# A change to a kernel

A Trainium2 kernel in raw Bass. Each change is traced through the code before it is run; then its result is given, and at the end why.

## The inputs

From the reference program:

~~~python
D_MODEL = 1024
BATCH = 1
SEQ = 512
DEPTH = 2
HEAD_DIM = 64
ROPE_DIMS = HEAD_DIM // 4
ROPE_THETA = 500000.0
Q_BLOCK = 128
CONV_W = 3
CONV_WIDTH = 512
DIFF_HEADS = 4
DIFF_V_DIM = 2 * HEAD_DIM
NSA_HEADS = 8
NSA_GROUPS = 2
NSA_HPG = NSA_HEADS // NSA_GROUPS
CMP_BLOCK = 32
CMP_STRIDE = 16
SEL_BLOCK = 64
SEL_TOPK = 16
N_LOCAL_SEL = 2
WINDOW = 512
PHI_HIDDEN = 128
BRANCH_WIDTH = 512
N_BRANCHES = 3
D_FF = 2816
ALPHA = (2 * DEPTH) ** 0.25
BETA = (8 * DEPTH) ** -0.25
LN_EPS = 1e-5
NEG = -1e30
BIG = 1e30
COL_SIZES = (CONV_WIDTH, CONV_WIDTH, CONV_WIDTH,
             DIFF_HEADS * 2 * HEAD_DIM, DIFF_HEADS * 2 * HEAD_DIM, DIFF_HEADS * DIFF_V_DIM,
             NSA_HEADS * HEAD_DIM, 6 * NSA_GROUPS * HEAD_DIM, N_BRANCHES * NSA_HEADS,
             N_BRANCHES * D_MODEL)
D_IN = sum(COL_SIZES)
SPLIT_POINTS = tuple(int(c) for c in np.cumsum(COL_SIZES)[:-1])
GRID_W = 64
CTX_LEN = 256
EPS = 1e-6
NEG_2 = -1e30
FOURIER_WIDTH = D_MODEL // 2
NA_KH = 8
def setup_inputs(seed=0):
    out = dict(first_inputs(seed))
    for name, value in second_inputs(seed + 1).items():
        if name != "x":
            out[name + "_2"] = value
    return out
def setup_inputs(seed=0):
    import zlib
    import numpy as np
    out = dict(_drawn_inputs(seed))
    spreads = {}
    factors = {'diff_lambda': 6.265,
     'diff_subln': 8.0,
     'nsa_cmp_pos': 7.435,
     'ffn_conv_b': 5.475,
     'ada_b_2': 2.976,
     'norm1_g_2': 8.0,
     'norm2_g_2': 6.324,
     'ev_q_norm_2': 8.0,
     'ev_k_norm_2': 8.0,
     'ev_sink_2': 8.0,
     'od_q_norm_2': 8.0,
     'od_k_norm_2': 8.0,
     'od_rel_bias_2': 25.041}
    for name, (base, spread) in spreads.items():
        noise = np.random.default_rng([zlib.crc32(name.encode()), seed]).standard_normal(out[name].shape)
        drawn = base * np.exp(spread * noise) if base else spread * noise
        out[name] = __import__('jax').numpy.asarray(drawn.astype(out[name].dtype))
    for name, factor in factors.items():
        out[name] = (out[name] * factor).astype(out[name].dtype)
    return out
~~~

## The kernel

This version passes the check below. Parts that the changes do not touch are left out, as marked.

~~~python
import math
from contextlib import ExitStack
import numpy as np
import concourse.bass as bass
from concourse import mybir
F32 = mybir.dt.float32
F32R = mybir.dt.float32r
ALU = mybir.AluOpType
ACT = mybir.ActivationFunctionType
AX = mybir.AxisListType
P = 128
D = 1024
S = 512
# ... lines 14 to 18 left out
PW = 2048
# ... lines 20 to 26 left out
def panel_plan():
    plan = []
    def kcols(w, cols):
        a = w[:, cols]
        k = a.shape[0] // P
        return a.reshape(k, P, a.shape[1]).transpose(1, 0, 2).reshape(P, -1)
    def add(tag, width, fn):
        plan.append((tag, width, fn))
    ada = [(l, q) for l in range(DEPTH) for q in range(48)]
    def add_ada(n=1):
        for _ in range(n):
# ... lines 38 to 44 left out
        for part, c0 in (("dq", 1536), ("dk", 2048), ("dv", 2560)):
# ... lines 46 to 118 left out
    def ffn(l):
        for part, (j0, j1) in enumerate(PARTS):
            for j in range(j0, j1):
                add((("gu", j), l), 2048, lambda i, l=l, j=j: kcols(np.concatenate(
                    [i["ffn_w_gate_2"][l][:, j * P:j * P + P], i["ffn_w_up_2"][l][:, j * P:j * P + P]], axis=1),
                    np.arange(256)))
            for m in range(8 if part < 2 else 7):
                n = P if m < 6 or part < 2 else 2 * P
# ... lines 127 to 136 stand in the diff
    f = np.float32
    p = np.arange(P)
    out = {}
    out["ident"] = np.eye(P, dtype=f)
    out["tri"] = np.concatenate([np.zeros((P, 3 * P), f), np.where(p[None, :] > p[:, None], f(NEG), f(0))], axis=1).astype(f)
    inv = (f(500000.0) ** (-np.arange(0, 16, 2, dtype=f) / f(16))).astype(f)
# ... lines 143 to 158 left out
    after = np.where(p[None, :] <= p[:, None], f(0), f(NEG)).astype(f)
# ... lines 160 to 180 left out
        both = np.stack([cl * z, -sl * z], axis=0).astype(f)
        both = both.reshape(2, n // P, P, n).transpose(2, 0, 1, 3).reshape(P, -1)
# ... lines 183 to 186 left out
    p, rows = np.arange(P), np.arange(8)
# ... lines 188 to 195 left out
        c0 = np.clip(qc - 8, 0, 48)[:, None]
        near = (kc[None, :] >= c0) & (kc[None, :] < c0 + 16)
        b = rel[:, kr[None, :] - qr[:, None] + 7, np.clip(kc[None, :] - qc[:, None] + 15, 0, 30)]
        out.append(np.where(near[None], b, np.float32(NEG)))
    return np.concatenate(out, axis=2)
def offsets(pairs):
    out, at = {}, 0
# ... lines 203 to 241 left out
    def __init__(self, ap):
        self.ap = ap
        self.free = []
class Ring:
    def __init__(self, banks):
        self.banks = banks
        self.n = 0
    def next(self):
        b = self.banks[self.n % len(self.banks)]
        self.n += 1
        return b
# ... lines 253 to 257 left out
class Lane:
    def __init__(self, sem):
        self.sem = sem
        self.after = {}
    def begin(self, eng):
        self.eng, self.n, self.seen = eng, 0, {}
    def wait_ge(self, sem, value):
        if value > self.seen.get(sem.name, 0):
            self.seen[sem.name] = value
            self.eng.wait_ge(sem, value)
# ... lines 268 to 273 left out
M0 = 17800
def build(nc, wts, cst1, cst2, big, par, crow, lamb, xin, xT, ctxT, relb, out):
# ... lines 276 to 282 left out
    with ctx:
        def sem(name):
            return ctx.enter_context(nc.semaphore(name))
        def buf(name, shape, off, dt=F32):
            n = int(np.prod(shape[1:]))
            assert off + n <= 53200 and off % 8 == 0, (name, off, n)
            return nc.alloc_sbuf_tensor_at(name, shape, dt, offset=BASE + 4 * off).ap()
        ps = ctx.enter_context(nc.psum_tensor("ps", [P, 8, 512], F32))
        banks = [Bank(ps[:, b, :]) for b in range(8)]
        lanes = {e: Lane(sem("done_" + e)) for e in ("pe", "act", "dve", "pool")}
        order = []
        def add(kind, **fields):
            u = Rec(fields, kind=kind, id=len(order))
            order.append(u)
            return u
        def PE(u):
            return "pe", u.id
        def ACT_(u):
            return "act", u.id
        def DVE(u):
            return "dve", u.id
        def POOL(u):
            return "pool", u.id
        def now(*which):
            return [(e, len(order) - 1) for e in which or ("pe", "act", "dve", "pool")]
        def at(token, less=0):
            where, n = token
            if where in lanes:
                return lanes[where].sem, lanes[where].after.get(n, 0) - less
            return token
        NRAW, NLT, NHL = 2, 2, 2
        RAW = [buf(f"raw{i}", [P, PW], i * PW) for i in range(NRAW)]
        LT = [buf(f"lt{i}", [P, 1024], 2 * PW + i * 1024) for i in range(NLT)]
# ... lines 316 to 334 left out
        def Q(name):
            a, w = poff[name]
            return PR[:, a:a + w]
# ... lines 338 to 344 left out
        small, turns, light, lows = [], [], [], []
        tick = [0]
        hook = {"gen": None, "rate": 12}
        def later(queue, wait, fn):
            queue.append((tick[0] + wait, fn))
        def run_later(queue, n=1 << 20, force=False):
            while queue and n and (force or queue[0][0] <= tick[0]):
                queue.pop(0)[1]()
                n -= 1
        def bg():
            if hook["gen"] is not None:
                try:
                    next(hook["gen"])
                except StopIteration:
                    hook["gen"] = None
        def finish_bg():
            while hook["gen"] is not None:
                bg()
                tick[0] += 1
                for queue in (turns, small, light):
                    run_later(queue, 1)
            run_later(turns, force=True)
        def step():
            tick[0] += 1
            run_later(turns, 1)
            run_later(lows, 1)
            run_later(small, 4)
            run_later(light, 1)
            if tick[0] * hook["rate"] // 12 > (tick[0] - 1) * hook["rate"] // 12:
                bg()
# ... lines 375 to 380 left out
        for n, (tag, w, _) in enumerate(plan):
# ... lines 382 to 441 left out
                def done(*tok):
                    slots[1][2][slot] = list(tok)
                    pump()
# ... lines 445 to 451 left out
                def done(*tok):
                    hl_free[h] = list(tok)
                    take_up(st["got"] + 2)
            p.done = done
            return p
        def dense(out_, sh, sl, mh, ml, first, last, end, x, weights=None, free=()):
            return PE(add("dense", out=out_, sh=sh, sl=sl, mh=mh, ml=ml, first=first, last=last, end=end,
                          weights=weights, x=list(x), free=list(free)))
        def split(src, h, l, came, free=()):
            return DVE(add("split", src=src, h=h, l=l, came=list(came), free=[t for t in free if t]))
        def evac(dst, src, came, func=None, scale=1.0, bias=0.0, free=()):
            return ACT_(add("evac", dst=dst, src=src, func=func or ACT.Copy, scale=scale, bias=bias, came=list(came), free=list(free)))
        def of_part(per_k, n0):
            return per_k[n0 >= S] if isinstance(per_k, tuple) else per_k
        def fm_chunk(p, m, nk, xh, xl, ns, ring, x=(), ready_=None):
# ... lines 467 to 502 left out
        def turn_blocks(b, srcs, came):
            return PE(add("turn_blocks", b=b.ap, srcs=srcs, eye=ident, came=list(came), free=b.free + [tab]))
        stored = [None]
        def fence(*extra, stores=True):
            w = now() + ([stored[0]] if stored[0] and stores else []) + list(extra)
            add("fence", all=w)
            return w
        sq = [0]
        def stat(n=1):
            a = sq[0] if sq[0] + n <= 248 else 0
            sq[0] = a + n
            return ST[:, a:a + n]
# ... lines 515 to 520 left out
        TOK = [(0, S)]
# ... lines 522 to 529 left out
        run_later(lows, force=True)
# ... lines 531 to 534 left out
        GR, AT = Ring(banks[0:3]), Ring(banks[5:7])
        FR = Ring(banks[0:7])
# ... lines 537 to 554 left out
        def mix(l):
# ... lines 556 to 558 left out
            MG = buf(f"mg{l}", [P, 8, S], z0 + 4096)
# ... lines 560 to 592 left out
                def turn():
                    b2 = GR.next()
                    u = add("rope", b=b2.ap, tmp=tmp, t1=t1, dst=dst, came=a, free=b2.free)
                    b2.free = tmp_free[0] = [DVE(u)]
                    rt[key] = DVE(u)
                    if then:
                        then(DVE(u))
# ... lines 600 to 660 left out
            SA = banks[3:5]
# ... lines 662 to 706 left out
                def s1():
                    causal_scores(DQ[:, h, i * P:i * P + P], DK[:, h, :], i, [rt["dq"], rt["dk"]], z)
                def weigh():
                    z["w"] = DVE(add("diff_weights", p0=z["p"][0], p1=z["p"][1], r=z["r"], inv=stat(2), c1=stat(), lam=LAM[:, 5:6],
                                     lam_t=lam_t, came=z["x"]))
# ... lines 712 to 722 left out
                    def scale():
                        z["o"] = DVE(add("diff_scale", o=OB[:, i, :], rs=rs, by=1.0 - LAM_INIT[l], came=[POOL(u), ACT_(u)]))
                    later(turns, 3, scale)
                    if i == 3:
                        def turn():
                            b2 = AT.next()
                            t = turn_blocks(b2, [OB[:, k, :] for k in range(4)], [z["o"]])
                            of[0] = [t]
                            y_t["b"] = evac(YB[:, h, :], b2.ap, [t], scale=Q(("sub", l)))
                            b2.free = [y_t["b"]]
# ... lines 733 to 736 left out
                def s1():
                    z["e"], w = room(256)
                    p = z["p"] = z["e"].ap[:, 0:8 * NCMP]
                    u = add("cmp_scores", s=ps[:, 3:5, 0:4 * NCMP], p=p, p_free=w, max=stat(8), came=[rt["nq"], cc_t[0]], free=SA[0].free,
                            parts=[(SA[g].ap[:, i * NCMP:i * NCMP + NCMP], NQ[g * 64:g * 64 + 64, c, i * P:i * P + P],
                                    KCP[g * 64:g * 64 + 64, 0:NCMP]) for i in range(4) for g in range(2)])
                    SA[0].free = [DVE(u)]
                    z["x"] = ACT_(u)
                def weigh():
                    z["w"] = DVE(add("cmp_weights", p=z["p"], sum=stat(8), inv=stat(8), s=stat(8),
                                     gate=NG[:, :, 3 * c:3 * c + 13:12].rearrange("p i g -> p g i"), ng=ng_t[0], came=z["x"]))
# ... lines 748 to 767 left out
                def s1():
                    causal_scores(NQ[:, c, i * P:i * P + P], KS[:, src, :], i, [rt["nq"], rt["ks"]], z)
                def weigh():
                    a = 3 * c + 1 + src
                    z["w"] = DVE(add("gated_weights", p=z["p"], r=z["r"], inv=stat(2), s=stat(2), gate=NG[:, i, a:a + 13:12],
                                     ng=ng_t[0], came=z["x"]))
# ... lines 774 to 814 left out
                def turn():
                    b2 = GR.next()
                    u = add("gate_turn", out=[b2.ap[:, i * 24:i * 24 + 24] for i in range(4)], g=[g[:, i * P:i * P + P] for i in range(4)],
                            eye=K("ident")[0:24, 0:24], came=a, free=b2.free)
                    ng_t[0] = evac(NG[:, :, :], b2.ap[:, 0:96].rearrange("p (i n) -> p i n", i=4), [PE(u)])
                    b2.free = [ng_t[0]]
                later(turns, 6, turn)
            KC, VC = MG[:, 0, :], MG[:, 1, :]
# ... lines 823 to 920 left out
        def layer_norm(l, which, tag, act_of, a_ks, xres, pieces, xkeep, piece_done=None):
# ... lines 922 to 994 left out
            if not last2:
                pg, pb_ = get((("lng", which), l), 1), get((("lnb", which), l), 1)
                for i in range(4):
                    def gain(i=i):
                        u = add("ln_gain", x=XT[:, i, :], g=pg.v[:, 0, :], b=pb_.v[:, 0, :], g_t=pg.w, b_t=pb_.w, came=turned_t[7])
                        if i == 3:
                            pg.done(DVE(u))
                            pb_.done(DVE(u))
                            add("load", dst=xkeep.rearrange("(i p) n -> p i n", p=P), src=XT[:, :, :], sem=s_xd, free=[DVE(u)])
# ... lines 1004 to 1031 left out
        HH = buf("hh", [P, 8, 768], M0 + 14336, F32R)
        HL = buf("hl", [P, 8, 768], M0 + 20480, F32R)
        SA = buf("sa", [P, 768], M0 + 32768)
        SQ = [buf("sq0", [P, 768], M0 + 34336), buf("sq1", [P, 768], M0 + 33536)]
        TT = [buf("tt0", [P, 768], M0 + 33536), buf("tt1", [P, 768], M0 + 34336)]
        GM = buf("gm", [P, 8, 2], M0 + 34304)
        BOTH = [(0, S), (S, 768)]
# ... lines 1039 to 1064 left out
        def early_tables(free):
            add("load", dst=CT2[:, P:], src=cst2[:, P:], sem=s_ct2, free=free)
        def early_piece(k1, t):
# ... lines 1068 to 1070 left out
            if k1 == 14:
                add("load", dst=XC[:, :, :], src=ctxT.rearrange("(k p) t -> p k t", p=P), sem=s_xc, free=[t])
# ... lines 1073 to 1080 left out
        early.update(tables=early_tables, piece=early_piece, sums=early_sums)
        def second():
            nonlocal tab
            tab, bigw = (s_ct2, 16), (s_big, 16)
            add("load", dst=BT[:, :], src=big, sem=s_big, free=now("pe", "act", "dve"))
# ... lines 1086 to 1092 left out
            def norm(l, which, both, grid=False):
# ... lines 1094 to 1097 left out
                td, hs = [None, None], ([], [])
# ... lines 1099 to 1106 left out
                def rows(j, k0, k1, rb):
# ... lines 1108 to 1121 left out
                def spread(j, d):
                    a, b = n[j]
                    sa_free[j] = [PE(add("spread", out=banks[6 + j].ap[:, 0:b - a], ones=K2("ones"), d=SA[:, a:b], came=d, free=banks[6 + j].free))]
                    return sa_free[j][0]
                if rs_t[0] is None:
                    rs_t[0] = root(0, banks[6])
                d0 = diagonal(0)
                rb = spread(0, d0)
                rows(0, 0, 2, rb)
                if both:
                    if rs_t[1] is None:
                        rs_t[1] = root(1, banks[7])
# ... lines 1134 to 1139 stand in the diff
                else:
                    rows(0, 2, 8, rb)
                rs_t[:] = [None, None]
                return hs
            def residual(b, mc, j, l, which, sums=True, grid=False):
                g0 = 16 if which == 1 else 40
                gate = MOD[:, l, g0 + mc, j:j + 1]
                u = add("residual", came=b.w, part=(by_column(b.ap), gate, by_row(XX[:, mc, :])) if grid else
                        (b.ap[:, 0:(S, C)[j]], gate, (XX, XC)[j][:, mc, :]))
                b.free = [DVE(u)]
# ... lines 1150 to 1158 stand in the diff
                if both and sums and ms[-1] == 7:
                    todo.sort(key=lambda x: (x[0] // 2, x[1]))
                for m, j in todo:
                    if both and sums and (ms[m], j) == (7, 1):
                        rs_t[0] = root(0, banks[6])
                    t = part(m, j)
                p.done(t)
            def ffn2(l, ns):
                both = len(ns) == 2
                h_ks = norm(l, 2, both)
# ... lines 1169 to 1173 left out
                for part, (j0, j1) in enumerate(PARTS):
                    prev = now("pe")[0]
                    g_ks = []
                    for j in range(j0, j1):
                        p = get((("gu", j), l), 8)
                        halves = both_chunks(p, 8, HH, HL, ns, FR, h_ks, j == 0)
# ... lines 1180 to 1189 left out
                    for m in range(8 if part < 2 else 7):
                        p = get((("wd", part, m), l), j1 - j0)
                        ms = [m] if m < 6 or part < 2 else [6, 7]
                        project(p, ms, j1 - j0, GH, GL, g_ks, l, 2, both, part == 2 and l == 0)
                        if part == 2 and l == 1:
                            add("load", dst=out[ms[0] * P:ms[-1] * P + P, :].rearrange("(k p) t -> p k t", p=P),
                                src=XX[:, ms[0]:ms[-1] + 1, :], sem=s_out, free=list(xr_t))
# ... lines 1197 to 1210 stand in the diff
                    if len(self.row) > 2:
                        self.turn(self.row.pop(0))
                def end(self):
                    self.scale(self.row[-1])
# ... lines 1215 to 1250 stand in the diff
                                    p.h[:, k, 0:width], p.l[:, k, 0:width], k == 0, k == 7, k == 7, [h_ks[0][k]],
                                    *((p.w, b.free) if k == 0 else ()))
                        step()
                for b in bs:
                    b.free_too = []
                return bs
            def attend(pairs, PB, PTB, sets, turn_banks, stages=((0, 0), (1, 1), (4, 5), (2, 3), (3, 4))):
# ... lines 1258 to 1260 left out
                def pair(n, it):
                    z = {}
                    w, nk = it["w"], it["w"] // P
                    j, jt = n % len(PB), n % len(PTB)
                    def s1():
                        b, c1 = SR2.next(), max(w, 512)
                        parts = [[(b.ap[:, g * c1 + o_:g * c1 + o_ + k[g].shape[-1]], it["q"][g], k[g]) for o_, k in it["k"]] for g in range(2)]
                        if w == 640:
                            a, e = parts
                            groups = [[a[0], e[3], a[1], e[4], *a[2:]], e[:3]]
                        else:
                            groups = [[x for two in zip(*parts) for x in two]]
                        z["r"], z["es"] = stat(2), stat(2)
                        u = add("pair_scores", p=[PB[j][:, g * w:g * w + w] for g in range(2)], s=[b.ap[:, g * c1:g * c1 + w] for g in range(2)], groups=groups,
                                plus=it["plus"](), least=it["least"], nb=stat(2), sum=z["r"], es=z["es"], sink=it["sink"],
# ... lines 1276 to 1283 left out
                    def s2():
                        z["t"] = []
                        free = ptf[jt]
                        for k0 in range(0, 2 * nk, 4):
# ... lines 1288 to 1290 left out
                            dst, src = PTB[jt][:, k0 * P:k1 * P], b.ap[:, 0:(k1 - k0) * P]
# ... lines 1292 to 1298 left out
                    def s3():
                        b, c0 = it["bank"], it["col"]
# ... lines 1301 to 1315 left out
            def score_set(members):
                b = Bank(ps[:, members[0]:members[-1] + 1, :].rearrange("p a n -> p (a n)"))
                b.free = sum((banks[a].free for a in members), [])
                return b
            nothing = lambda *_: None
            def even():
                h_ks = norm(0, 1, True)
                FT = buf("ft", [P, 4, 768], M0)
                QT = buf("eqt", [P, 4, 768], M0 + 3072)
                KT = buf("ekt", [P, 768], M0 + 6144)
                VT = buf("evt", [P, 6, P], M0 + 32000)
                NS = RS[:, 0, 0:8]
                AF = [[buf(f"af{i}", [P, 512], M0 + (34048, 34560, 19968)[i])[:, :] for i in range(3)],
                      [LT[0][:, 0:512], LT[0][:, 512:1024], LT[1][:, 0:512]]]
                OH, OL = buf("eoh", [P, 4, 768], M0 + 3072, F32R), buf("eol", [P, 4, 768], M0, F32R)
                ns_t = DVE(add("minus_sink", ns=NS, sink=Q("sink")))
                for q in range(2):
                    p = get((("ef", q), 0), 8)
                    for m, r in enumerate(both_chunks(p, 8, HH, HL, BOTH, FR, h_ks, q == 0)):
# ... lines 1335 to 1345 stand in the diff
                            v_t = evac(VT[:, i, :], b.ap[:, 128:256], [t])
                            b.free_too = [v_t]
                        def place_(b2, t2, q=q, i=i):
                            if q < 2:
                                last_t["q"] = evac(QT[:, 2 * q:2 * q + 2, i * P:i * P + P],
                                                   b2.ap[:, 0:256].rearrange("p (a n) -> p a n", a=2), [t2])
                            else:
                                last_t["q"] = evac(KT[:, i * P:i * P + P], b2.ap[:, 0:P], [t2])
                            return last_t["q"]
                        hd.push(b, t, i, 4 if q < 2 else 2, Q("evq") if q < 2 else Q("evk"), i < 4, place_, q < 2)
                def B(name):
                    a, w_ = boff[name]
# ... lines 1358 to 1370 left out
                def tokens(g):
                    y = 1 - g % 2
                    for j, (name, n, i0) in enumerate((("fl", 4, 0), ("fc", 2, 4))):
                        b, (n0, n1) = DR.next(), BOTH[j]
                        f = B(name).rearrange("p (s i n) -> p s i n", s=2, i=n)
                        for i in range(n):
                            z, c0 = (i0 + i) // 2, i % 2 * 256
# ... lines 1378 to 1388 left out
                PTB = [buf(f"ept{i}", [P, 1280], M0 + (6912, 32768)[i]) for i in range(2)]
                o_ks, pairs = ([None] * 4, [None] * 4), []
                win = K2("win")
                for c in range(4):
                    for i in range(6):
                        halves = [slice(g * 64, g * 64 + 64) for g in range(2)]
# ... lines 1395 to 1400 left out
                        def finish(b, t, c=c, n0=0 if i < 4 else 512, n=512 if i < 4 else 256):
                            o_ks[n0 > 0][c] = split(b.ap[:, 0:n], OH[:, c, n0:n0 + n], OL[:, c, n0:n0 + n], [t], [ft_read[c]])
                            assert ft_read[c]
                            return o_ks[n0 > 0][c]
                        pairs.append(dict(
                            w=w, q=[QT[pp, c, i * P:i * P + P] for pp in halves],
                            k=[(y * P, [KT[pp, j * P:j * P + P] for pp in halves]) for y, j in enumerate(blocks)],
                            plus=lambda w0=w0, w=w: [win[:, w0:w0 + w]] * 2, plus_t=[tab], scored=nothing,
                            least=[NS[:, h:h + 1] for h in (c, c + 4)], sink=[Q("sink")[:, h:h + 1] for h in (c, c + 4)],
                            came=[last_t["q"]], v=[[VT[:, j, g * 64:g * 64 + 64] for j in blocks] for g in range(2)],
                            v_t=[v_t], bank=banks[5], col=(i if i < 4 else i - 4) * P, first=i in (0, 4),
                            last=i in (3, 5), finish=finish))
# ... lines 1413 to 1424 left out
                            residual(b, 4 * q + m, j, 0, 1, False)
                    p.done(t)
                finish_bg()
                for b in banks[0:3]:
                    b.free = now("dve")
                for q in range(2):
# ... lines 1431 to 1520 stand in the diff
            ffn2(1, TOK)
        mix(0)
        ffn1(0)
        mix(1)
        ffn1(1)
        flush()
        second()
        def pe_program(T, pe):
            def matmul(*a, **kw):
                return T.matmul(*a, skip_group_check=True, **kw)
            for u in order:
# ... lines 1532 to 1584 left out
                elif kind == "diff_out":
                    for t in u.came:
                        pe.wait_ge(*at(t))
                    pe.wait_ge(*at(u.v_t))
# ... lines 1589 to 1685 left out
        def act_program(A, act):
            for u in order:
# ... lines 1688 to 1698 left out
                elif kind == "evac":
# ... lines 1700 to 1702 left out
                    if u.func == ACT.Copy and u.scale == 1.0:
                        A.activation(u.dst, u.src, ACT.Copy).then_inc(*act.inc())
                    else:
                        act.wait_ge(*prm)
                        A.activation(u.dst, u.src, u.func, scale=u.scale).then_inc(*act.inc())
# ... lines 1708 to 1796 left out
        def dve_program(V, dve):
# ... lines 1798 to 1815 left out
            for u in order:
# ... lines 1817 to 1876 left out
                elif kind == "cmp_scores":
                    dve.wait_ge(*at(PE(u)))
# ... lines 1879 to 1928 left out
                elif kind == "ln_scale":
                    dve.wait_ge(*dve.own())
                    V.bn_aggr(u.rs[:, 12:14], u.rs[:, 0:12]).then_inc(*dve.inc())
# ... lines 1932 to 1939 left out
                elif kind in ("ln_split", "ln_halves"):
                    dve.wait_ge(*at(ACT_(u)))
# ... lines 1942 to 1948 left out
                elif kind == "up_conv":
                    dve.wait_ge(*at(ACT_(u)))
                    stt(u.h[:, 1:], u.b[:, 0:S - 1], u.taps[:, 1:2], u.h[:, 1:], ALU.mult, ALU.add)
                    stt(u.h[:, 2:], u.b[:, 0:S - 2], u.taps[:, 0:1], u.h[:, 2:], ALU.mult, ALU.add)
                elif kind == "glu":
                    dve.wait_ge(*at(ACT_(u)))
# ... lines 1955 to 1986 left out
                elif kind == "head_squares":
                    dve.wait_ge(*at(ACT_(u)))
# ... lines 1989 to 2012 left out
                elif kind == "pair_scores":
                    dve.wait_ge(*at(PE(u)))
                    for t in u.plus_t + u.p_free:
                        dve.wait_ge(*at(t))
                    for g in range(2):
                        like = (lambda x: x.rearrange("p (a n) -> p a n", a=2)) if len(u.plus[g].shape) == 3 else (lambda x: x)
                        dve.wait_ge(*dve.own())
                        V.tensor_tensor_reduce(like(u.p[g]), like(u.s[g]), u.plus[g], -1.0, u.least[g], ALU.add, ALU.min,
                                               u.nb[:, g:g + 1]).then_inc(*dve.inc())
# ... lines 2022 to 2030 left out
                elif kind == "evac_dve":
# ... lines 2032 to 2035 left out
                    V.tensor_copy(u.dst, u.src).then_inc(*dve.inc())
                dve.after[u.id] = dve.n
        def pool_program(G, pool):
            def tt(o_, a, b, op):
                pool.wait_ge(*pool.own())
                G.tensor_tensor(o_, a, b, op).then_inc(*pool.inc())
            def ts(o_, a, s1, s2, op0, op1=None):
                pool.wait_ge(*pool.own())
                (G.tensor_scalar(o_, a, s1, s2, op0, op1) if op1 else G.tensor_scalar(o_, a, s1, s2, op0)).then_inc(*pool.inc())
            def inv_sqrt(o_, a):
                tt(o_, a, HALF.to_broadcast([P, a.shape[-1]]), ALU.pow)
            for u in order:
# ... lines 2048 to 2051 left out
                    G.memset(HALF, -0.5).then_inc(*pool.inc())
                    pool.wait_ge(*pool.own())
                    G.memset(ONE, 1.0).then_inc(*pool.inc())
                elif kind == "fence":
                    for t in u.all:
                        pool.wait_ge(*at(t))
# ... lines 2058 to 2063 stand in the diff
                elif kind == "diff_out":
                    pool.wait_ge(*at(ACT_(u)))
                    ts(u.rr, u.ss, 1.0 / P, 1e-5, ALU.mult, ALU.add)
                    inv_sqrt(u.rs, u.rr)
                elif kind == "ln_scale":
                    pool.wait_ge(*at(DVE(u), 1))
# ... lines 2070 to 2084 left out
        def sp_program(Y, sp):
            for u in order:
                if u.kind == "load":
                    for t in u.free:
                        sp.wait_ge(*at(t))
                    Y.dma_start(u.dst, u.src).then_inc(u.sem, 16)
# ... lines 2091 to 2099 left out
        def _(eng):
# ... lines 2101 to 2144 left out
~~~

## The check

Each version is built for the chip and then run in the instruction-level simulator with its race detector on. The run must end, and the outputs must be finite and agree with the reference within bounds. A version can fail by a data race, a semaphore race, a deadlock, NaN or inf, wrong values, a read of memory that it has not written, or a refusal by the build. The simulator fills memory that was never written with NaN and refuses most reads of bytes that still belong to an earlier tile.

## Change 1, to the kernel above

~~~diff
--- before.py
+++ after.py
@@ -127,10 +127,12 @@
                 add((("wd", part, m), l), (j1 - j0) * n, lambda i, l=l, j0=j0, j1=j1, m=m, n=n: kcols(
                     i["ffn_w_down_2"][l][j0 * P:j1 * P], np.arange(m * P, m * P + n)))
     ffn(0)
-    for q in range(12):
-        add((("oqkv", q), 1), 2048, lambda i, q=q: kcols(i["od_w_in_2"][0], np.arange(q * 256, q * 256 + 256)))
+    for g in range(4):
+        for q in (g, 4 + g, 8 + g):
+            add((("oqkv", q), 1), 2048, lambda i, q=q: kcols(i["od_w_in_2"][0], np.arange(q * 256, q * 256 + 256)))
     for q in range(4):
-        add((("oo", q), 1), 2048, lambda i, q=q: kcols(i["od_w_out_2"][0], np.arange(q * 256, q * 256 + 256)))
+        add((("oo", 0, q), 1), 6 * 256, lambda i, q=q: kcols(i["od_w_out_2"][0][:6 * P], np.arange(q * 256, q * 256 + 256)))
+    add((("oo", 1, 0), 1), 2048, lambda i: kcols(i["od_w_out_2"][0][6 * P:], np.arange(D)))
     ffn(1)
     return plan
 def const_tables():
@@ -1134,6 +1136,13 @@
                     rows(0, 2, 5, rb)
                     d1 = diagonal(1)
                     rows(0, 5, 8, rb)
+                    if grid:
+                        rc = []
+                        def ctx_row(k):
+                            if k == 0:
+                                rc.append(spread(1, d1))
+                            rows(1, k, k + 1, rc[0])
+                        return hs, ctx_row
                     def ctx_rows():
                         rows(1, 0, 8, spread(1, d1))
                     later(turns, 10, ctx_rows)
@@ -1150,9 +1159,9 @@
                 xr_t[:] = [DVE(u)]
                 if sums:
                     square(mc, j, DVE(u))
-            def project(p, ms, nk, xh, xl, per_k, l, which, both, sums, grid=False):
+            def project(p, ms, nk, xh, xl, per_k, l, which, both, sums, grid=False, ring=FR):
                 def part(m, j):
-                    (b,), t = fm_chunk(p, m, nk, xh, xl, [BOTH[j]], FR, [], per_k)
+                    (b,), t = fm_chunk(p, m, nk, xh, xl, [BOTH[j]], ring, [], per_k)
                     residual(b, ms[m], j, l, which, sums, grid)
                     return t
                 todo = [(m, j) for m in range(len(ms)) for j in range(1 + both)]
@@ -1197,14 +1206,21 @@
             U = [buf(f"u{i}", [P, 256], M0 + 33536 + 256 * i) for i in range(3)]
             UQ = [buf(f"uq{i}", [P, 256], M0 + 34336 + 256 * i) for i in range(2)]
             class Heads:
-                def __init__(self):
+                def __init__(self, ring, lags=None, u=U, uq=UQ):
+                    self.ring, self.lags, self.U, self.UQ = ring, lags, u, uq
                     self.n = 0
                     self.row = []
-                    self.u_free, self.q_free = [[], [], []], [[], []]
-                def push(self, b, t, tile, nh, g_row, rope, place_, query):
+                    self.u_free, self.q_free = [[] for _ in u], [[] for _ in uq]
+                def push(self, b, t, tile, nh, g_row, rope, place_, query, soon=False):
                     x = Rec(b=b, t=t, tile=tile, nh=nh, g=g_row, rope=rope, place=place_, n=self.n, query=query)
                     self.n += 1
                     self.squares(x)
+                    if self.lags:
+                        if soon:
+                            return x
+                        later(turns, self.lags[0], lambda: self.scale(x))
+                        later(turns, self.lags[1], lambda: self.turn(x))
+                        return
                     self.row.append(x)
                     if len(self.row) > 1:
                         self.scale(self.row[-2])
@@ -1215,36 +1231,37 @@
                     while self.row:
                         self.turn(self.row.pop(0))
                 def squares(self, x):
-                    nh, w_, j = x.nh, x.nh * 64, x.n % 2
+                    nh, w_, j = x.nh, x.nh * 64, x.n % len(self.UQ)
                     x["rs"] = stat(nh)
-                    x["rt"] = POOL(add("head_squares", b=x.b.ap[:, 0:w_], q=UQ[j][:, 0:w_], nh=nh, ss=stat(nh), rr=stat(nh), rs=x.rs,
+                    x["rt"] = POOL(add("head_squares", b=x.b.ap[:, 0:w_], q=self.UQ[j][:, 0:w_], nh=nh, ss=stat(nh), rr=stat(nh), rs=x.rs,
                                        by=1.0 if x.query else 1.0 / 64, eps=64e-6 if x.query else 1e-6, came=x.t, free=self.q_free[j]))
                 def scale(self, x):
                     b, nh, w_, tile = x.b, x.nh, x.nh * 64, x.tile
-                    u = add("head_scale", u=U[x.n % 3][:, 0:w_], q=UQ[x.n % 2][:, 0:w_], b=b.ap[:, 0:w_], nh=nh,
+                    u = add("head_scale", u=self.U[x.n % len(self.U)][:, 0:w_], q=self.UQ[x.n % len(self.UQ)][:, 0:w_], b=b.ap[:, 0:w_], nh=nh,
                             rs=x.rs.rearrange("p (h o) -> p h o", o=1).to_broadcast([P, nh, 64]), came=x.rt,
-                            free=self.u_free[x.n % 3], rope=x.rope, g=None if x.g is None else x.g.rearrange(
+                            free=self.u_free[x.n % len(self.U)], rope=x.rope, g=None if x.g is None else x.g.rearrange(
                                 "p (o n) -> p o n", o=1).to_broadcast([P, nh, 64]),
                             cos=K2("r2")[:, tile * 64:tile * 64 + 32] if x.rope else None,
                             sin=K2("r2")[:, tile * 64 + 32:tile * 64 + 64] if x.rope else None, tab=tab)
                     b.free = b.free_too + [DVE(u)]
-                    self.q_free[x.n % 2] = [DVE(u)]
+                    self.q_free[x.n % len(self.UQ)] = [DVE(u)]
                     x["d"] = DVE(u)
                 def turn(self, x):
-                    u, b2 = U[x.n % 3], FR.next()
+                    u, b2 = self.U[x.n % len(self.U)], self.ring.next()
                     t = turn_blocks(b2, [u[:, y * P:y * P + P] for y in range(x.nh // 2)], [x.d])
-                    self.u_free[x.n % 3] = [t]
+                    self.u_free[x.n % len(self.U)] = [t]
                     b2.free = [x.place(b2, t)]
-            def tm_bank(p, i, h_ks, width=256):
-                b = FR.next()
-                b.free_too = []
+            def tm_bank(p, i, h_ks, ring, width=256):
+                b = ring.next()
+                b.free_too, free, b.free = [], b.free, None
                 for k in range(8):
                     t = dense(b.ap[:, 0:width], HH[:, k, i * P:i * P + P], HL[:, k, i * P:i * P + P],
                               p.h[:, k, 0:width], p.l[:, k, 0:width], k == 0, k == 7, k == 7, [h_ks[i >= 4][k]],
-                              *((p.w, b.free) if k == 0 else ()))
+                              *((p.w, free) if k == 0 else ()))
+                    step()
                 return b, t
-            def tm_first(p, h_ks, width=256):
-                bs = [FR.next() for _ in range(4)]
+            def tm_first(p, h_ks, ring, width=256):
+                bs = [ring.next() for _ in range(4)]
                 for k in range(8):
                     for i, b in enumerate(bs):
                         b.w = dense(b.ap[:, 0:width], HH[:, k, i * P:i * P + P], HL[:, k, i * P:i * P + P],
@@ -1335,11 +1352,11 @@
                         for b, (n0, n1) in zip(r, BOTH):
                             f_t = evac(FT[:, 2 * q + m, n0:n1], b.ap[:, 0:n1 - n0], [b.w])
                             b.free = [f_t]
-                hd, last_t = Heads(), {}
+                hd, last_t = Heads(FR), {}
                 for q in range(3):
                     p = get((("eqkv", q), 0), 8)
                     for i in range(6):
-                        b, t = tm_bank(p, i, h_ks)
+                        b, t = tm_bank(p, i, h_ks, FR)
                         if i == 5:
                             p.done(t)
                         if q == 2:
@@ -1431,90 +1448,164 @@
                     p = get((("eo", 1, q), 0), 4)
                     project(p, range(4 * q, 4 * q + 4), 4, OH, OL, o_ks, 0, 1, True, True)
             def odd():
-                h_ks = norm(1, 1, True, True)
+                h_ks, ctx_row = norm(1, 1, True, True)
+                at_norm = now()
                 QT = buf("oqt", [P, 8, S], M0)
-                KT = buf("okt", [P, 8, 768], M0 + 26624)
-                VX = buf("ovx", [P, 4, D], M0 + 4096)
-                VC = buf("ovc", [P, 2, D], M0 + 12288)
-                hd, last_t = Heads(), {}
-                for q in range(12):
-                    p = get((("oqkv", q), 1), 8)
-                    n = 4 if q < 4 else 6
-                    firsts = tm_first(p, h_ks) if q == 0 else []
-                    run_later(turns, force=True)
-                    for i in range(n):
-                        b, t = (firsts[i], firsts[i].w) if firsts else tm_bank(p, i, h_ks)
-                        if i == n - 1:
-                            p.done(t)
-                        if q >= 8:
-                            if hd.row:
-                                hd.end()
-                            dst = (VX[:, i, :] if i < 4 else VC[:, i - 4, :])[:, (q - 8) * 256:(q - 8) * 256 + 256]
-                            v_t = evac(dst, b.ap[:, 0:256], [t])
-                            b.free = [v_t]
-                            continue
-                        def place_(b2, t2, i=i, q=q):
-                            src = b2.ap[:, 0:256].rearrange("p (a n) -> p a n", a=2)
-                            if q >= 4:
-                                at_ = [(KT, 2 * q - 8, i * P, 0, P, Q("odk"))]
-                            elif i == 0:
-                                at_ = [(QT, 2 * q, 448, 0, 64, Q("odq")), (QT, 2 * q, 0, 64, P, Q("odq"))]
-                            else:
-                                at_ = [(QT, 2 * q, i * P - 64, 0, P, Q("odq"))]
-                            for T_, c0, n0, a0, a1, gain in at_:
-                                last_t["q"] = evac(T_[:, c0:c0 + 2, n0:n0 + a1 - a0], src[:, :, a0:a1], [t2], scale=gain)
-                            return last_t["q"]
-                        hd.push(b, t, i, 4, None, False, place_, q < 4)
-                w = fence()
-                OH = buf("oh", [P, 8, S], M0, F32R)
+                KT = [buf(f"okt{i}", [P, 2, 768], M0 + 26624 + 1536 * i) for i in range(2)]
+                VX = [buf(f"ovx{i}", [P, 4, 256], M0 + 4096 + 1024 * i) for i in range(2)]
+                VC = [buf(f"ovc{i}", [P, 2, 256], M0 + 6144 + 512 * i) for i in range(2)]
+                OH = buf("oh", [P, 8, S], M0 + 14336, F32R)
                 OL = buf("ol", [P, 8, S], M0 + 18432, F32R)
-                E = buf("oe", [P, 13, 256], M0 + 14336)
-                PB = [buf(f"opb{i}", [P, 1024], M0 + 22528 + 1024 * i) for i in range(4)]
-                PTB = [buf(f"opt{i}", [P, 1024], M0 + 32768 + 1024 * i) for i in range(2)]
+                E = buf("oe", [P, 13, 256], M0 + 29696)
+                PB = [buf(f"opb{i}", [P, 1024], M0 + 12288 + 1024 * i) for i in range(2)] + [LT[0][:, :]]
+                PTB = [[buf(f"opt{i}{g}", [P, 512], M0 + w) for g, w in enumerate(ws)] for i, ws in enumerate(((7168, 7680), (33024, 34848)))]
+                ring, SB, OB, TR = Ring([banks[1], banks[2], banks[0]]), banks[4:6], banks[7], Ring([banks[6], banks[3]])
                 s_e = [sem(f"s_e{i}") for i in range(4)]
-                e_free = [w] * 4
-                zero_t = POOL(add("zeros", bufs=(E[:, 12, :],)))
+                e_free, zero_t = [at_norm] * 4, [None]
                 def load_bias(h):
                     e_ = E[:, 3 * (h % 4):3 * (h % 4) + 3, :].rearrange("p v n -> p (v n)")
                     add("load", dst=e_, src=relb[h], sem=s_e[h % 4], free=e_free[h % 4])
-                for h in range(4):
-                    load_bias(h)
-                o_ks, pairs = [None] * 8, []
-                for c in range(8):
+                pb_free, pt_free = [[], [], []], [[], []]
+                q_t, k_t, v_t, group_out = [None] * 4, [None] * 4, [None] * 4, [None] * 4
+                groups, o_ks, plain = [0], [None] * 8, [None] * 8
+                def pair(n):
+                    g4, c, i, j, jt = n // 8, n // 4, n % 4, n % 3, n % 2
+                    y, x = g4 % 2, c % 2
+                    halves = [slice(g * 64, g * 64 + 64) for g in range(2)]
+                    kt = KT[y][:, x, :]
+                    near = [(0, kt[:, i * P:i * P + 256])] if i < 3 else [(0, kt[:, 384:512]), (P, kt[:, 0:P])]
+                    keys = near + [(256, kt[:, 512:768])]
+                    z = {}
+                    def s1():
+                        v = [3 * ((2 * c + g) % 4) + (0, 1, 1, 2)[i] for g in range(2)]
+                        z["r"] = stat(2)
+                        u = add("pair_scores", p=[PB[j][:, g * 512:g * 512 + 512] for g in range(2)], s=[b.ap for b in SB],
+                                groups=[[(b.ap[:, o_:o_ + k.shape[-1]], QT[pp, c, i * P:i * P + P], k[pp, :])
+                                         for o_, k in keys for b, pp in zip(SB, halves)]],
+                                plus=[E[:, a::12 - a, :] for a in v], least=[3e38] * 2, nb=stat(2), sum=z["r"], es=None, sink=None,
+                                came=[q_t[g4], k_t[g4]], plus_t=[zero_t[0]] + [(s_e[h % 4], 16 * (h // 4 + 1)) for h in (2 * c, 2 * c + 1)],
+                                free=SB[0].free + SB[1].free, p_free=pb_free[j])
+                        for b in SB:
+                            b.free = [DVE(u)]
+                        z["a"] = ACT_(u)
+                        if i == 3:
+                            for h in (2 * c + 4, 2 * c + 5):
+                                if h < 16:
+                                    e_free[h % 4] = [DVE(u)]
+                                    load_bias(h)
+                    def weigh():
+                        z["e"] = DVE(add("pair_weights", r=z["r"], es=None, zz=None, inv=stat(2),
+                                         p=[PB[j][:, g * 512:g * 512 + 512] for g in range(2)], came=z["a"]))
+                        z["t"] = []
+                    def turn(g):
+                        b = TR.next()
+                        t = turn_blocks(b, [PB[j][:, k * P:k * P + P] for k in range(4 * g, 4 * g + 4)], [z["e"]])
+                        b.free = [evac(PTB[jt][g], b.ap, [t], free=pt_free[jt])]
+                        z["t"] += b.free
+                        pb_free[j] = [t]
+                    def out_():
+                        o4 = OB.ap[:, i * P:i * P + P]
+                        u = add("pair_out", out=[o4[pp, :] for pp in halves], p=PTB[jt], n=4, came=z["t"] + [v_t[g4]],
+                                v=[[V_[:, k, h * 64:h * 64 + 64] for V_, k in ((VX[y], i), (VX[y], (i + 1) % 4), (VC[y], 0), (VC[y], 1))]
+                                   for h in (2 * x, 2 * x + 1)], free=OB.free if i == 0 else [])
+                        pt_free[jt] = [PE(u)]
+                        if i == 3:
+                            if c < 6:
+                                plain[c] = evac(QT[:, c, :], OB.ap, [PE(u)])
+                                OB.free = [plain[c]]
+                            else:
+                                o_ks[c] = split(OB.ap, OH[:, c, :], OL[:, c, :], [PE(u)])
+                                OB.free = [o_ks[c]]
+                            if x:
+                                group_out[g4] = PE(u)
+                    return weigh, s1, out_, lambda: turn(0), lambda: turn(1)
+                def heads_part():
+                    fly, n = [None] * 4, 0
+                    while n < 32 or any(fly):
+                        new = n < 32 and n // 8 < groups[0]
+                        fly = [pair(n) if new else None] + fly[:3]
+                        n += new
+                        if not any(fly):
+                            yield
+                        for stage, age in ((0, 1), (1, 0), (2, 3), (3, 2), (4, 2)):
+                            if fly[age]:
+                                fly[age][stage]()
+                                yield
+                hd = Heads(TR, (8, 14), U[:2] + [LT[1][:, a:a + 256] for a in (0, 512)], UQ + [LT[1][:, 256:512]])
+                def old(g):
+                    while g >= 2 and group_out[g - 2] is None:
+                        bg()
+                    return [group_out[g - 2]] if g >= 2 else []
+                def place_q(g, i):
+                    at_ = [(448, 0, 64), (0, 64, P)] if i == 0 else [(i * P - 64, 0, P)]
+                    def place_(b2, t2):
+                        src = b2.ap[:, 0:256].rearrange("p (a n) -> p a n", a=2)
+                        for n0, a0, a1 in at_:
+                            q_t[g] = evac(QT[:, 2 * g:2 * g + 2, n0:n0 + a1 - a0], src[:, :, a0:a1], [t2], scale=Q("odq"))
+                        return q_t[g]
+                    return place_
+                def place_k(g, i):
+                    def place_(b2, t2):
+                        src = b2.ap[:, 0:256].rearrange("p (a n) -> p a n", a=2)
+                        k_t[g] = evac(KT[g % 2][:, :, i * P:i * P + P], src, [t2], scale=Q("odk"), free=old(g))
+                        return k_t[g]
+                    return place_
+                hook["gen"], hook["rate"] = heads_part(), 3.9
+                early_heads = []
+                for g in range(4):
+                    p = get((("oqkv", g), 1), 8)
+                    firsts = tm_first(p, h_ks, Ring(SB + [banks[0], banks[3]])) if g == 0 else []
                     for i in range(4):
-                        halves = [slice(g * 64, g * 64 + 64) for g in range(2)]
-                        near = [(0, KT[:, c, i * P:i * P + 256])] if i < 3 else [(0, KT[:, c, 384:512]), (P, KT[:, c, 0:P])]
-                        keys = [(o_, [k[pp, :] for pp in halves]) for o_, k in near + [(256, KT[:, c, 512:768])]]
-                        def plus(c=c, i=i):
-                            v = [3 * ((2 * c + g) % 4) + (0, 1, 1, 2)[i] for g in range(2)]
-                            return [E[:, a::12 - a, :] for a in v]
-                        def scored(t, c=c, i=i):
-                            if i == 3:
-                                for h in (2 * c + 4, 2 * c + 5):
-                                    if h < 16:
-                                        e_free[h % 4] = [t]
-                                        load_bias(h)
-                        def finish(b, t, c=c):
-                            o_ks[c] = split(b.ap, OH[:, c, :], OL[:, c, :], [t])
-                            return o_ks[c]
-                        pairs.append(dict(
-                            w=512, q=[QT[pp, c, i * P:i * P + P] for pp in halves], k=keys, plus=plus,
-                            plus_t=[zero_t] + [(s_e[h % 4], 16 * (h // 4 + 1)) for h in (2 * c, 2 * c + 1)], scored=scored, least=[3e38] * 2, sink=None, came=[last_t["q"]],
-                            v=[[V_[:, j, h * 64:h * 64 + 64] for V_, j in ((VX, i), (VX, (i + 1) % 4), (VC, 0), (VC, 1))]
-                               for h in (2 * c, 2 * c + 1)],
-                            v_t=[v_t], bank=banks[6 + c % 2], col=i * P, first=i == 0, last=i == 3, finish=finish))
-                for _ in attend(pairs, PB, PTB, [score_set((0, 1)), score_set((2, 3))], banks[4:6]):
-                    pass
-                for b in banks[0:4]:
+                        b, t = (firsts[i], firsts[i].w) if firsts else tm_bank(p, i, h_ks, ring)
+                        if i == 3:
+                            p.done(t)
+                        x = hd.push(b, t, i, 4, None, False, place_q(g, i), True, g == 0)
+                        if g == 0:
+                            early_heads.append(x)
+                            if i:
+                                hd.scale(early_heads[i - 1])
+                    if g == 0:
+                        hd.scale(x)
+                        for y in range(8):
+                            later(light, 4 + 3 * y, lambda y=y: ctx_row(y))
+                        for y, x in enumerate(early_heads):
+                            later(turns, 8 + 2 * y, lambda x=x: hd.turn(x))
+                        zero_t[0] = POOL(add("zeros", bufs=(E[:, 12, :],), came=now("pe", "act", "dve")))
+                        for h in range(4):
+                            load_bias(h)
+                    p = get((("oqkv", 4 + g), 1), 8)
+                    for i in range(6):
+                        b, t = tm_bank(p, i, h_ks, ring)
+                        if i == 5:
+                            p.done(t)
+                        hd.push(b, t, i, 4, None, False, place_k(g, i), False)
+                    p = get((("oqkv", 8 + g), 1), 8)
+                    for i in range(6):
+                        b, t = tm_bank(p, i, h_ks, ring)
+                        dst = (VX[g % 2][:, i, :] if i < 4 else VC[g % 2][:, i - 4, :])
+                        v_t[g] = evac(dst, b.ap[:, 0:256], [t], free=old(g))
+                        b.free = [v_t[g]]
+                    p.done(t)
+                    groups[0] = g + 1
+                for c in range(6):
+                    while plain[c] is None:
+                        bg()
+                    o_ks[c] = split(QT[:, c, :], OH[:, c, :], OL[:, c, :], [plain[c]], [t])
+                hook["rate"] = 15
+                run_later(turns, force=True)
+                ring = Ring(banks[0:3])
+                for q in range(4):
+                    p = get((("oo", 0, q), 1), 6)
+                    if q:
+                        project(p, [2 * q, 2 * q + 1], 6, OH, OL, o_ks, 1, 1, False, False, True, ring)
+                        continue
+                    for m, (b,) in enumerate(both_chunks(p, 6, OH, OL, TOK, ring, o_ks, True)):
+                        residual(b, m, 0, 1, 1, False, True)
+                finish_bg()
+                for b in SB:
                     b.free = now("dve")
-                fence()
-                for q in range(4):
-                    p = get((("oo", q), 1), 8)
-                    if q:
-                        project(p, [2 * q, 2 * q + 1], 8, OH, OL, o_ks, 1, 1, False, True, True)
-                        continue
-                    for m, (b,) in enumerate(both_chunks(p, 8, OH, OL, TOK, FR, o_ks, True)):
-                        residual(b, m, 0, 1, 1, grid=True)
+                p = get((("oo", 1, 0), 1), 2)
+                project(p, range(8), 2, OH[:, 6:8, :], OL[:, 6:8, :], o_ks[6:], 1, 1, False, True, True, FR)
             even()
             ffn2(0, BOTH)
             odd()
@@ -2058,6 +2149,8 @@
                     pool.wait_ge(*pool.own())
                     G.memset(ST[:, 252:253], 0.0).then_inc(*pool.inc())
                 elif kind == "zeros":
+                    for t in u.came:
+                        pool.wait_ge(*at(t))
                     for z in u.bufs:
                         pool.wait_ge(*pool.own())
                         G.memset(z[tuple([slice(None)] * len(z.shape))], 0.0).then_inc(*pool.inc())
~~~

### Trace

1. Hunks in order.
 - Panel plan: the `oqkv` panels are reordered to g, 4+g, 8+g. `oo` becomes four panels of 6*256 = 1536 words and one of 2048.
 - `norm`: the grid case returns `hs, ctx_row` from inside the `both` branch.
 - `project`: takes a `ring`.
 - `Heads`: takes a ring, lags and U/UQ lists.
 - `tm_bank`: sets `b.free = None` and calls `step()` for each k.
 - `even`: passes FR.
 - `odd`: rewritten with new offsets. Banks are 1, 2, 0 (projections), 4 and 5 (scores), 7 (output), 6 and 3 (turns). It adds the background generator `heads_part` and drops the fences.
 - Pool `zeros`: waits for `u.came`.

2. Panels. `get` is called for g, 4+g, 8+g, then `("oo",0,q)`, then `("oo",1,0)`, which is plan order. `od_w_out_2[0][:6P]` with 256 columns gives nk=6. The last panel holds rows 6P on and 1024 columns, nk=2, with `range(8)` for m. Two residuals into XX with the same gate add up to the full K=1024 product. This closes.

3. SBUF, in words from M0.
 - QT 0..4096, VX 4096..6144, VC 6144..7168, PTB[0] 7168..8192, PB 12288..14336, HH/HL 14336..26624.
 - KT 26624..29696, E 29696..33024, PTB[1] 33024..33536 and 34848..35360. The room ends at 35400, so everything fits.
 - E row 12 is 32768..33024, which is SA[:, 0:256]. `zeros` waits for `now("pe","act","dve")` after the first query tiles, so token-row work on SA is past. The context part of SA, 33280..33536, lies under PTB[1][0]. That is first written for pair 1, whose scores wait for `k_t[0]`, and this comes from key tile 5, which needs `h_ks[1][7]`. This closes.
 - If the context rows use TT columns 512 up, they touch 34048..34304 and 34848..35104. `U[:2]` ends at 34048 and UQ spans 34336..34848, so they are clear. The body of `rows` is left out.

4. OH/OL overwrite HH/HL. For c<6, `split(QT[:, c, :], ..., [plain[c]], [t])` has t as the last V matmul. For c = 6, 7 the split waits for `pair_out` of pairs 27 and 31, recorded only after `groups[0] = 4`. The Trainium skill states that matmuls complete in program order, so those HH reads are done.

5. Can a ring reach a bank whose free is None? A push at tick T schedules its scale at T+8. The ring of three returns to that bank at T+16. The turns queue gets two entries per 8 ticks and drains one per tick. For g=0 the turns are due at 8, 10, 12, 14 and the first key scale at 16, so U[0] is turned before head 4 reuses it. In `even`, only the newest bank of six is None when `turn` takes one. This closes.

6. Pair pipeline. PB[n%3] is rewritten by s1 of n+3, one iteration after the turns of n. PTB[n%2] is rewritten at iteration n+4, after `out_` of n at n+3. SB.free is the DVE read of the scores. The four column slices of bank 7 are finished in turn, and a later first matmul clears bits, not data, as the Trainium skill says of PSUM. E slots reload after the DVE read at i==3, and their waits of 16*(h//4+1) match one load per use.

7. `old(g)` may call `bg()` inside `place_k`, after `turn_blocks` wrote b2 and before `b2.free` is renewed. Could a pair's turns then take b2 with a stale free? Group 0's output needs 1+2+4+5*5+4+3+1 = 40 generator calls. Ticks from `groups[0] = 1` to the first such placement are 128+32+8+14 = 182, and 182*3.9/12 is about 59 calls. So `group_out[0]` is already set. For g=3 the gap is again 182 ticks against about 40 calls. The loop does not run there.

8. `norm` for the grid case. Its opening and end are printed:
 `if rs_t[0] is None: rs_t[0] = root(0, banks[6])`
 and, at function level after the branch, `rs_t[:] = [None, None]` and `return hs`. The new `return hs, ctx_row` sits before those two lines. In `norm(1, 1, True, True)`, rs_t[0] and rs_t[1] are both non-None once the `is None` tests have passed. Before the change the path fell through to the reset; now both tokens survive.

9. Who clears or renews rs_t[0] before `ffn2(1, TOK)`? `project` sets it only under `if both and sums and (ms[m], j) == (7, 1)`. Every `project` call in the new `odd` passes both=False, and the q=0 chunks call `residual` directly with sums False. The last `project` passes sums True, so squares of the updated XX are accumulated, but no printed line turns them into a root. Then `norm(1, 2, False)` finds `rs_t[0]` not None and skips `root(0, banks[6])`. `diagonal(0)` then runs without a new root of the updated XX. The bodies of `square`, `root` and `diagonal` are left out; nothing printed resets the tokens there, and the reset at the end of `norm` is the mechanism shown.

10. What does that give? The stale token names completed work, so no wait hangs. The data read instead of a new root was written earlier and is likely finite. The second norm of layer 1 scales XX after the attention residual by a factor that was not computed from it. The FFN input is wrong, so the output is likely finite and off.

11. Ordering after the removed fence. The final `project` waits for `o_ks[6:]`, taken after `finish_bg()`. FR banks 4 and 5 get `now("dve")`; 3 carries its evacuation token. SQ over UQ and PTB[1][1] is written after a residual that follows `pair_out` 31. No race appears. `zeros` reads `u.came`; whether another caller lacks it is in left-out lines.

12. Weighing. The surest fault is the skipped reset of `rs_t`: it happens on every schedule and leads to a wrong normalisation in the last FFN. The banks, buffers and semaphores traced all close, so the run should end with finite numbers that disagree with the reference. What remains doubtful is a hidden reset, or an error small enough for the bounds.

Verdict before the run: it gives wrong values (chance of passing: 20 in 100).

### Result

The version failed with a data race.

~~~text
RaceCondition: Single-core race (core 0)
WRITE(sa_75) without proper synchronization with prior op WRITE(sa_75) which is Pool instruction #267, but this WRITE is only synchronized with Pool instructions through #262.
Prior Instruction I-33995 :  PL TensorTensor wait:S[done_pool]>=261 out=[dt.float32@sa_75_set:[[768, 128], [1, 512]]] in=[dt.float32@sa_75_set:[[768, 128], [1, 512]], dt.float32@sq1_77_set:[[768, 128], [1, 512]]] op=AluOpType.add  update:S[done_pool]++1
Current Instruction I-32869 : DVE TensorTensor wait:S[done_dve]>=2854 out=[dt.float32@sa_75_set:[[768, 128], [1, 512]]] in=[dt.float32@ct1_57_set:[[1916, 128], [0, 4], [1, 128]], dt.float32@st_61_set+240:[[256, 128], [1, 4], [0, 128]]] op=AluOpType.mult  update:S[done_dve]++1
~~~

## Trying a fix

Step 9 names the skipped reset. Likely in `norm(1, 2, False)`, DVE's diagonal write to `sa_75`, columns 0 to 511, skips the root's wait: it is ordered only through Pool #262, not the sum #267. The grid return must clear both tokens.

~~~diff
--- before.py
+++ after.py
@@ -1143,4 +1143,5 @@
                                 rc.append(spread(1, d1))
                             rows(1, k, k + 1, rc[0])
+                        rs_t[:] = [None, None]
                         return hs, ctx_row
                     def ctx_rows():
~~~

With the tokens cleared, `norm(1, 2, False)` calls `root(0, banks[6])` again, which likely waits for the last Pool sum before the diagonal overwrites SA. The context diagonal is already made, and the old deferred rows also ran after the reset, so clearing early should harm nothing. The race lies late in the program, so most of the new attention has likely passed; wrong values or a later race in the last FFN remain possible. Chance of passing: 85 in 100.

The patched version passed the check.

The run confirms that clearing both tokens before the grid return is enough for the check; the patched version was not run on a chip. The patch cures the fault: the root is called again and no part of the change is given up. That the root waits for the last Pool sum rested on left-out lines, as the try's "likely" says. No other early return from `norm` is printed.

## Why change 1 failed

A completion token is also an order. An operation skipped because its token is still set takes its waits with it, so every later access that relied on those waits needs another path to the latest writer. Before the change both branches of `norm` fell through to `rs_t[:] = [None, None]`. The Trainium skill's architecture page says that the engines run in parallel and are ordered only by semaphores, so a chip would be harmed, and the skipped root would give wrong values even with lucky timing.

The trace in hindsight. Steps 8 and 9 reached the cause. Step 10 stopped short. Its sentence "The stale token names completed work, so no wait hangs" is true, but it took a wrong factor to be the only cost.

Step 9 had itself noted that the last `project` accumulates squares. The printed `spread` reads `d=SA[:, a:b]` with `came=d`, so `diagonal` very likely fills SA, the row that step 3 calls token-row work. Asking who last wrote SA, and which wait covers it, would have led to the sums that the skipped `root` had to consume.

Step 11 said "No race appears" after looking at SQ, banks and outputs but not at SA, and that sentence is false. Step 12 therefore ranked wrong values first, although the race detector stops the run before any output is compared. Its conclusion that "the run should end with finite numbers that disagree with the reference" is false as well: the run ended in the race on SA. The patched version no longer has the wrong norm.

To carry over. When an early return skips the reset of a cached completion token, list the buffers that the skipped producer read, and check whether the next access to each still waits for its latest writers; stale data and a lost ordering come together.
